# A change to a kernel

A Trainium2 kernel in raw Bass. Each change is traced through the code before it is run; then its result is given, and at the end why.

## The inputs

From the reference program:

~~~python
D_MODEL = 2048
BATCH = 1
SEQ = 256
DEPTH = 1
MLA_HEADS = 16
MLA_QK_DIM = 128
MLA_V_DIM = 128
MLA_Q_RANK = 512
MLA_KV_RANK = 256
IDX_HEADS = 16
IDX_DIM = 64
IDX_TOPK_MAX = 256
Q_BLOCK = 128
GLA_HEADS = 4
GLA_KEY_DIM = D_MODEL // 2
GLA_VAL_DIM = D_MODEL
GLA_GATE_RANK = 16
GLA_GATE_TAU = 16.0
GLA_CHUNK = 64
FFN_HIDDEN = -(-8 * D_MODEL // (3 * 256)) * 256
N_MIXERS = 2
DEEPNORM_ALPHA = (2 * DEPTH) ** 0.25
DEEPNORM_BETA = (8 * DEPTH) ** -0.25
NORM_EPS = 1e-5
kernel_name = "hybrid_dsa_gla_deepnorm"
_drawn_inputs = setup_inputs
def setup_inputs(seed: int = 0) -> dict:
    key = jax.random.key(seed)
    ks = iter(jax.random.split(key, 64))
    def nrm(shape, scale):
        return jax.random.normal(next(ks), shape, jnp.float32) * scale
    def gain(n):
        return 1.0 + nrm((n,), 0.02)
    D, F = D_MODEL, FFN_HIDDEN
    beta = DEEPNORM_BETA
    inp = {"x": nrm((BATCH, SEQ, D), 1.0)}
    inp["l0_w_in"] = nrm((D, MLA_Q_RANK + MLA_KV_RANK + IDX_DIM + IDX_HEADS), D ** -0.5)
    inp["l0_q_norm"] = gain(MLA_Q_RANK)
    inp["l0_kv_norm"] = gain(MLA_KV_RANK)
    inp["l0_w_uq"] = nrm((MLA_Q_RANK, MLA_HEADS * MLA_QK_DIM), MLA_Q_RANK ** -0.5)
    inp["l0_w_qidx"] = nrm((MLA_Q_RANK, IDX_HEADS * IDX_DIM), MLA_Q_RANK ** -0.5)
    inp["l0_w_uk"] = nrm((MLA_HEADS, MLA_QK_DIM, MLA_KV_RANK), MLA_KV_RANK ** -0.5)
    inp["l0_w_uv"] = nrm((MLA_HEADS, MLA_KV_RANK, MLA_V_DIM), MLA_KV_RANK ** -0.5)
    inp["l0_w_out"] = nrm((MLA_HEADS * MLA_V_DIM, D), beta * (MLA_HEADS * MLA_V_DIM) ** -0.5)
    inp["l0_ln1_g"] = gain(D)
    inp["l0_ln1_b"] = nrm((D,), 0.02)
    inp["l0_ffn_gate"] = nrm((D, F), D ** -0.5)
    inp["l0_ffn_up"] = nrm((D, F), D ** -0.5)
    inp["l0_ffn_down"] = nrm((F, D), beta * F ** -0.5)
    inp["l0_ln2_g"] = gain(D)
    inp["l0_ln2_b"] = nrm((D,), 0.02)
    inp["l1_w_in"] = nrm((D, 2 * GLA_KEY_DIM + 2 * GLA_VAL_DIM + GLA_GATE_RANK), D ** -0.5)
    inp["l1_w_gk_up"] = nrm((GLA_GATE_RANK, GLA_KEY_DIM), GLA_GATE_RANK ** -0.5)
    inp["l1_b_gk"] = nrm((GLA_KEY_DIM,), 0.1)
    inp["l1_head_norm"] = gain(GLA_VAL_DIM // GLA_HEADS)
    inp["l1_w_out"] = nrm((GLA_VAL_DIM, D), beta * GLA_VAL_DIM ** -0.5)
    inp["l1_ln1_g"] = gain(D)
    inp["l1_ln1_b"] = nrm((D,), 0.02)
    inp["l1_ffn_gate"] = nrm((D, F), D ** -0.5)
    inp["l1_ffn_up"] = nrm((D, F), D ** -0.5)
    inp["l1_ffn_down"] = nrm((F, D), beta * F ** -0.5)
    inp["l1_ln2_g"] = gain(D)
    inp["l1_ln2_b"] = nrm((D,), 0.02)
    return inp
def setup_inputs(seed=0):
    import zlib
    import numpy as np
    out = dict(_drawn_inputs(seed))
    spreads = {}
    factors = {'l0_q_norm': 5.219,
     'l0_kv_norm': 8.0,
     'l0_ln1_g': 2.674,
     'l0_ln1_b': 2.734,
     'l0_ln2_g': 2.791,
     'l0_ln2_b': 2.75}
    for name, (base, spread) in spreads.items():
        noise = np.random.default_rng([zlib.crc32(name.encode()), seed]).standard_normal(out[name].shape)
        drawn = base * np.exp(spread * noise) if base else spread * noise
        out[name] = __import__('jax').numpy.asarray(drawn.astype(out[name].dtype))
    for name, factor in factors.items():
        out[name] = (out[name] * factor).astype(out[name].dtype)
    return out
~~~

## The kernel

This version passes the check below. Parts that the changes do not touch are left out, as marked.

~~~python
from contextlib import ExitStack
import numpy as np
import concourse.bass as bass
from concourse import mybir
F32 = mybir.dt.float32
F32R = mybir.dt.float32r
ACT = mybir.ActivationFunctionType
ALU = mybir.AluOpType
AX = mybir.AxisListType
P = 128
D = 2048
S = 256
TOK = S // P
KD = D // P
# ... lines 15 to 28 left out
KQ = Q_RANK // P
# ... lines 30 to 37 left out
RAW_ELEMS = 2048
HALF = RAW_ELEMS // 2
RING = 4
IN_COLS = S + W_IN
IN_SLOTS = 7
IN_RING = 3
IN_HELD = 6
# ... lines 45 to 53 left out
R_OUT = R_GROUP + 2 * GROUPS
R_FFN = R_OUT + KD
# ... lines 56 to 64 left out
CHUNKS = D // 512
LAST_PARTS = ((0, 0, 512), (1, 0, 512), (2, 0, 256), (2, 256, 512))
GC = 512
# ... lines 68 to 70 left out
DOWN_K = (2, 1) * 4 + (2, 2) * 8
DOWN_BLOCKS = len(DOWN_K) // 2
# ... lines 73 to 82 left out
FC = 2 * P
TILES = FFN // FC
TILE_HALVES = KD // 2
GU_EARLY = 5
T1_CHUNKS = (2, 3, 0, 1)
# ... lines 88 to 108 stand in the diff
    if k < HIGH_FIRST:
        return (2 * k, 0, S), (2 * k + 1, IN_CUT, IN_COLS)
    return ((k + HIGH_FIRST, 0, IN_COLS),)
def fills(r):
    return (r - R_QIDX) // RING + 1
def layer_kernel(nc, a):
    ctx = ExitStack()
    with ctx:
        def sb(name, shape, dt=F32):
# ... lines 118 to 134 stand in the diff
        small = sb("small", [P, 28])
        row_min = nc.alloc_sbuf_tensor_at("row_min", [P, 2, TOK], F32, offset=base_p5)
        row_sum = nc.alloc_sbuf_tensor_at("row_sum", [P, 2, TOK], F32, offset=base_p5 + 64)
        row_inv = nc.alloc_sbuf_tensor_at("row_inv", [P, 2, TOK], F32, offset=base_p5 + 128)
        diag = nc.alloc_sbuf_tensor_at("diag", [P, P], F32, offset=base_p5)
        def at(base):
            offset = [base]
            def place(name, shape, dt=F32):
                t = nc.alloc_sbuf_tensor_at(name, shape, dt, offset=offset[0])
                offset[0] += int(np.prod(shape[1:])) * 4
                return t
            return place
        place = at(base_a)
# ... lines 148 to 154 left out
        place = at(base_a)
        in_hi = place("in_hi", [P, IN_RING, IN_COLS], F32R)
        in_lo = place("in_lo", [P, IN_RING, IN_COLS], F32R)
        place = at(base_r)
        held_hi = place("held_hi", [P, IN_HELD, IN_COLS], F32R)
        held_lo = place("held_lo", [P, IN_HELD, IN_COLS], F32R)
        place = at(base_a)
        out_hi = place("out_hi", [P, RING, HALF], F32R)
        out_lo = place("out_lo", [P, RING, HALF], F32R)
        place = at(base_r + HEADS * 2 * S * 4)
        gu_hi = place("gu_hi", [P, GU_EARLY, HALF], F32R)
        gu_lo = place("gu_lo", [P, GU_EARLY, HALF], F32R)
        place = at(base_r)
        down_hi = place("down_hi", [P, RING, HALF], F32R)
        down_lo = place("down_lo", [P, RING, HALF], F32R)
        place = at(base_r)
# ... lines 171 to 176 left out
        place = at(base_r)
        more_hi = place("more_hi", [P, 4, HALF], F32R)
        more_lo = place("more_lo", [P, 4, HALF], F32R)
        place = at(base_r + 2 * IN_HELD * IN_COLS * 4)
# ... lines 181 to 188 left out
        masked = place("masked", [P, P])
        rms_g = place("rms_g", [P, KQ + KV])
# ... lines 191 to 198 stand in the diff
        rms_r = small[:, 24:28]
        mean_var = small[:, 12:16]
        eps = small[:, 16:17]
        ln_s = small[:, 18:20]
        ln_r = small[:, 20:22]
# ... lines 204 to 210 stand in the diff
        in_q_lo = sem("in_q_lo")
        table_set = sem("table_set")
# ... lines 213 to 217 left out
        hi_done = sem("hi_done")
        lo_done = sem("lo_done")
        pe_used = sem("pe_used")
# ... lines 221 to 265 left out
        x1_done = sem("x1_done")
# ... lines 267 to 270 left out
        ffn_full = sem("ffn_full")
        ffn_sig = sem("ffn_sig")
        ffn_hid = sem("ffn_hid")
# ... lines 274 to 276 left out
        s_step = sem("s_step")
        s_hi = sem("s_hi")
        s_lo = sem("s_lo")
        t_done = sem("t_done")
        seeded = sem("seeded")
        p5_done = sem("p5_done")
        p5_added = sem("p5_added")
        y_scaled = sem("y_scaled")
        y_done = sem("y_done")
        block = ctx.enter_context(nc.Block())
# ... lines 287 to 293 left out
        w_pairs = a["w_pairs"]
# ... lines 295 to 297 left out
        def used_ffn(i, h):
            n = TILE_HALVES - 1
            return (pe_used, USED_FFN + 3 + n * (i - 1) + h + 1) if h < n else (ffn_full, i + 1)
# ... lines 301 to 335 stand in the diff
        def split_place(v):
            return (more_hi, more_lo) if v in MORE else (w_hi, w_lo)
# ... lines 338 to 349 left out
        def _(sp):
# ... lines 351 to 366 left out
            for g in range(GROUPS):
# ... lines 368 to 370 left out
                if g == 0:
                    sp.dma_start(xn[:], a["x"].rearrange("(t p) d -> p t d", p=P)).then_inc(xn_full, 16)
# ... lines 373 to 376 left out
            sp.wait_ge(pv_full, HEADS)
            rows(ln1_rows, 0, ln1_rows_full)
            for i in range(2):
# ... lines 380 to 429 stand in the diff
                load_down(0, b)
            with sp.Fori(1, COL_GROUPS) as g:
                for b in range(DOWN_BLOCKS):
                    load_down(g, b)
            def store(n, t, c, c0=0, c1=512):
                sp.wait_ge(y_done, n)
                sp.dma_start(a["out"][t * P:(t + 1) * P, c * 512 + c0:c * 512 + c1],
                             xn[:, t, c * 512 + c0:c * 512 + c1]).then_inc(out_done, 16)
# ... lines 438 to 444 left out
        def _(act):
# ... lines 446 to 449 left out
            def hi_in(k):
                slot = k % IN_SLOTS
                for v, c0, c1 in in_parts(k):
# ... lines 453 to 456 left out
                    if k < KD - IN_HELD:
                        if k >= IN_RING:
                            act.wait_ge(pe_used, k - IN_RING + 1)
                        dst = in_hi[:, k % IN_RING, c0:c1]
                    else:
                        dst = held_hi[:, k - KD + IN_HELD, c0:c1]
                    act.activation(dst, raw_in[:, slot, c0:c1], ACT.Copy).then_inc(hi_done, 1)
            def hi_static(v):
                r, half = divmod(v, 2)
# ... lines 466 to 562 left out
            for s in range(HEADS + 4):
# ... lines 564 to 566 left out
                if 3 <= s < HEADS + 3:
                    act.wait_ge(pt_full, s - 2)
                    act.activation(prob_t[:, (s - 3) % 2, :], tp[:, 2, 0:KEYS], ACT.Copy).then_inc(pt_done, 1)
# ... lines 570 to 576 left out
                if s in PIECE_OF:
# ... lines 578 to 589 stand in the diff
                        h % 2, h // 2)
# ... lines 591 to 593 left out
            def hi_static_to(dst, used, r, half):
                if half == 0:
                    act.wait_ge(raw_full[r % RING], 16 * fills(r))
                if used is not None:
                    act.wait_ge(*used)
                act.activation(dst, raw[:, r % RING, half * HALF:(half + 1) * HALF], ACT.Copy).then_inc(hi_done, 1)
# ... lines 600 to 631 left out
            def silu_step(i):
# ... lines 633 to 635 left out
                act.activation(hid[:], banks_of(i)[:, :, 0:FC], ACT.Silu).then_inc(ffn_sig, 1)
            def hid_hi(i):
                act.wait_ge(ffn_turned, i + 1)
                act.activation(hid_of(i, 0), turned, ACT.Copy).then_inc(ffn_hi, 1)
            def tile_1():
                for h in range(TILE_HALVES):
                    used = used_ffn(0, h + RING) if h < RING else used_ffn(1, h - RING)
                    hi_loop(used, fills(R_FFN + h // 2) + 1, h % 2, h // 2)
                    if h == 3:
# ... lines 645 to 708 stand in the diff
                    hid_hi(TILES - 2)
# ... lines 710 to 712 left out
            with act.Fori(1, COL_GROUPS - 1) as g:
                for h in range(len(DOWN_K)):
                    down_half(h, g)
            for h in range(HELD + RING):
# ... lines 717 to 726 stand in the diff
            act.wait_ge(ident_done, 3)
            act.wait_ge(aggr_done, 4)
            act.activation(diag[:], ident[:], ACT.Copy, scale=mean_var[:, 2:3]).then_inc(diag_done, 1)
            sqrt_step(1, 4)
        @block.vector
        def _(dve):
# ... lines 733 to 756 left out
            def lo_static(v):
                r, half = divmod(v, 2)
# ... lines 759 to 833 left out
            for s in range(HEADS + 4):
# ... lines 835 to 856 left out
                if s == 0:
                    dve.wait_ge(lo_done, 2 * R_GROUP + 8)
# ... lines 859 to 862 left out
                if POOL_NORM < s <= HEADS:
                    dve.wait_ge(inv_done, s)
                    dve.wait_ge(prob_done, 2 * (s - 1))
# ... lines 866 to 876 stand in the diff
                if t == 0:
# ... lines 878 to 880 left out
                dve.scalar_tensor_tensor(out=part, in0=part, scalar=ALPHA, in1=acc[:, 2 * (g % 2) + t, :],
                                         op0=ALU.mult, op1=ALU.add).then_inc(res_done, 1)
                dve.wait_ge(res_done, n0 + TOK * g + t + 1)
                dve.bn_stats(stats[:, t, 6 * g:6 * g + 6], part).then_inc(stat_done, 1)
            def lo_to(dst, src_hi, v, slot, half, n=HALF):
                dve.wait_ge(hi_done, v + 1)
                dve.tensor_tensor(dst, raw[:, slot, half * HALF:half * HALF + n], src_hi,
                                  ALU.subtract).then_inc(lo_done, 1)
# ... lines 889 to 915 left out
            def centre(t, c, rows_, scaled):
                part = xn[:, t, c * 512:(c + 1) * 512]
# ... lines 918 to 977 left out
            def gate_up(i):
                dve.wait_ge(ffn_sig, i + 1)
                dve.tensor_tensor(hid[:], hid[:], banks_of(i)[:, :, FC:2 * FC], ALU.mult).then_inc(ffn_hid, 1)
            def hid_lo(i):
                dve.wait_ge(ffn_hi, i + 1)
                dve.tensor_tensor(hid_of(i, 1), turned, hid_of(i, 0), ALU.subtract).then_inc(ffn_lo, 1)
            def tile_1():
                for h in range(TILE_HALVES):
                    lo_loop(V_FFN + TILE_HALVES + h, h % 2, h // 2)
                    if h == 3:
# ... lines 988 to 1036 stand in the diff
            for g in range(COL_GROUPS):
                for h in range(len(DOWN_K)):
# ... lines 1039 to 1052 stand in the diff
            dve.scalar_tensor_tensor(out=acc[:, 3, :], in0=xn[:, 1, 3 * GC:4 * GC], scalar=ALPHA, in1=acc[:, 3, :],
                                     op0=ALU.mult, op1=ALU.add).then_inc(res_done, 1)
# ... lines 1055 to 1068 left out
            part = xn[:, 1, 3 * GC:4 * GC]
# ... lines 1070 to 1082 left out
        def _(pool):
# ... lines 1084 to 1102 left out
            def lo_pool(v):
                pool.wait_ge(hi_done, v + 1)
                pool.wait_ge(lo_done, v)
                w = v % RING
                pool.tensor_tensor(more_lo[:, w, :], raw[:, v // 2 % RING, v % 2 * HALF:(v % 2 + 1) * HALF],
                                   more_hi[:, w, :], ALU.subtract).then_inc(lo_done, 1)
# ... lines 1109 to 1111 left out
            for s in range(POOL_NORM):
                pool.wait_ge(inv_done, s + 1)
                for t, cols, n in blocks:
# ... lines 1115 to 1133 stand in the diff
        @block.tensor
        def _(pe):
# ... lines 1136 to 1416 left out
            def turn_hid(i):
                pe.wait_ge(ffn_hid, i + 1)
                if i > 0:
                    pe.wait_ge(ffn_lo, i)
                for c in range(2):
                    for t in range(TOK):
                        last = pe.transpose(turned[:, c, t * P:(t + 1) * P], hid[:, t, c * P:(c + 1) * P], ident[:])
                last.then_inc(ffn_turned, 1)
            def tile_1():
                for h in range(TILE_HALVES):
# ... lines 1427 to 1436 left out
                    last.then_inc(*((pe_used, 1) if h < TILE_HALVES - 1 else (ffn_full, 1)))
            def factor(q, what, x):
                if what[0] == "s":
                    return s_t[:, x, int(what[1]) - 1, q, :]
# ... lines 1441 to 1471 stand in the diff
                pe.wait_ge(seeded, 3 * p - 2)
                strassen(p, 2, "s2", u, False)
                strassen(p, 3, "a12", first[:, 0, :], False)
                pe.wait_ge(seeded, 3 * p - 1)
                strassen(p, 4, "s3", u, False)
# ... lines 1477 to 1490 stand in the diff
            for p in range(1, PAIRS):
                pair(p)
# ... lines 1493 to 1532 left out
            for c in range(CHUNKS - 1):
                pe.matmul(acc[:, c, :], diag[:], ln2_rows[:, 0, c * 512:(c + 1) * 512], start=False, stop=True,
                          skip_group_check=True).then_inc(shift_full, 1)
_OUT = ((1, S, D), "float32")
def kernel(**inputs):
# ... lines 1538 to 1545 left out
    uk = w["l0_w_uk"].reshape(GROUPS, GH, HD, KV, P).transpose(0, 4, 1, 3, 2).reshape(GROUPS, P, -1)
    uv = w["l0_w_uv"].reshape(GROUPS, GH, KV, P, HD).transpose(0, 3, 2, 1, 4).reshape(GROUPS, P, -1)
# ... lines 1548 to 1555 stand in the diff
        "w_qidx": k_tiles(w["l0_w_qidx"], P).reshape(2, 4, P, -1).transpose(0, 2, 1, 3).reshape(2, P, -1),
        "w_uq": uq,
# ... lines 1558 to 1564 stand in the diff
    }
# ... lines 1566 to 1576 left out
~~~

## The check

Each version is built for the chip and then run in the instruction-level simulator with its race detector on. The run must end, and the outputs must be finite and agree with the reference within bounds. A version can fail by a data race, a semaphore race, a deadlock, NaN or inf, wrong values, a read of memory that it has not written, or a refusal by the build. The simulator fills memory that was never written with NaN and refuses most reads of bytes that still belong to an earlier tile.

## Change 1, to the kernel above

~~~diff
--- before.py
+++ after.py
@@ -88,21 +88,27 @@
 T1_HALVES = (4, 5, 6, 7, 0, 1, 2, 3)
 USED_FFN = KD - 1 + (OUT_HALVES - 1) * COL_GROUPS
 PAIRS = TILES // 2
-QUADS = 2
-PAIR_K = 2 * QUADS
+QUADS = 4
 B11, B21, B12, B22 = range(4)
+T1, T3, T2, T4 = range(4)
 S1, S2, S3, S4 = range(4)
+GROUPS_OF = (None, 1) + (2,) * (PAIRS - 2)
 PRODUCTS = 7
-PLAIN = (KD - PAIR_K) // 2
-PAIR_HALVES = PRODUCTS + 2 * PLAIN
-PAIR_RING = 3
-PLAIN_LOADS = PLAIN
-PAIR_SIGNALS = PAIR_HALVES - 2
+PLAIN_SLOTS = 4
+def products(p):
+    return PRODUCTS * GROUPS_OF[p]
+def plain_halves(p):
+    return KD - 4 * GROUPS_OF[p]
+def halves(p):
+    return products(p) + plain_halves(p)
 V_FFN = 2 * R_FFN
 V_PAIRS = V_FFN + 2 * TILE_HALVES
-V_DOWN = V_PAIRS + PAIR_HALVES * (PAIRS - 1)
+V_PAIR = (None,) + tuple(V_PAIRS + sum(halves(q) for q in range(1, p)) for p in range(1, PAIRS + 1))
+V_DOWN = V_PAIR[PAIRS]
 USED_PAIRS = USED_FFN + 3 + TILE_HALVES - 1
-USED_DOWN = USED_PAIRS + PAIR_SIGNALS * (PAIRS - 1)
+USED_DOWN = USED_PAIRS + V_DOWN - V_PAIRS - 2 * (PAIRS - 1)
+PLAIN_BEFORE = (None,) + tuple(sum(plain_halves(q) for q in range(1, p)) for p in range(1, PAIRS + 1))
+T_BEFORE = (None,) + tuple(4 * sum(GROUPS_OF[1:p]) for p in range(1, PAIRS))
 DOWN_POS = V_DOWN % RING
 AFTER_IN = {R_QIDX: IN_SPLITS - 3, R_QIDX + 1: IN_SPLITS - 2, R_QIDX + 2: IN_SPLITS, R_QIDX + 3: IN_SPLITS}
 def in_parts(k):
@@ -118,17 +124,18 @@
             return ctx.enter_context(nc.sbuf_tensor(name, shape, dt))
         def sem(name):
             return ctx.enter_context(nc.semaphore(name))
-        raw = sb("raw", [P, PAIR_RING + QUADS, RAW_ELEMS])
+        raw = sb("raw", [P, PLAIN_SLOTS // 2 + QUADS, RAW_ELEMS])
         w_hi = sb("w_hi", [P, RING, HALF], F32R)
         w_lo = sb("w_lo", [P, RING, HALF], F32R)
         base_a = nc.sbuf_base
         act_t = sb("act_t", [P, KD, 2, S], F32R)
         base_r = nc.sbuf_base
         hid_t = sb("hid_t", [P, KF, 2, S], F32R)
+        base_x = nc.sbuf_base
         xn = sb("xn", [P, TOK, D])
+        s_t = nc.alloc_sbuf_tensor_at("s_t", [P, 2, 4, QUADS, P], F32R, offset=base_x)
         ident = sb("ident", [P, P])
         hid = sb("hid", [P, TOK, FC])
-        s_t = sb("s_t", [P, 2, 4, QUADS, P], F32R)
         base_p5 = nc.sbuf_base
         p5_s = sb("p5_s", [P, 2 * FC])
         stats = sb("stats", [P, TOK, COL_GROUPS * 6])
@@ -191,8 +198,8 @@
         ln1_rows = at(base_r + (KF * 2 * S - 2 * D) * 4)("ln1_rows", [P, 2, D])
         ln2_rows = at(base_a)("ln2_rows", [P, 2, D])
         place = at(base_r + (KF * 2 * S - 2 * D) * 4)
-        x1_t = place("x1_t", [P, QUADS, 2, S])
-        s_sum = place("s_sum", [P, 4, QUADS, P])
+        x1_t = place("x1_t", [P, 2, 2, 2, S])
+        s_sum = place("s_sum", [P, 2, 4, 2, P])
         ssq = small[:, 0:4]
         rms_v = small[:, 4:8]
         rstd4 = small[:, 8:12]
@@ -204,7 +211,11 @@
         table_in = sb("table_in", [P, 2])
         acc = ctx.enter_context(nc.psum_tensor("acc", [P, 4, 512], F32))
         tp = ctx.enter_context(nc.psum_tensor("tp", [P, 4, 512], F32))
-        raw_full = [sem(f"raw_full{i}") for i in range(PAIR_RING + QUADS)]
+        raw_full = [sem(f"raw_full{i}") for i in range(RING)]
+        plain_full = [sem(f"plain_full{i}") for i in range(PLAIN_SLOTS)]
+        quad_full = [sem(f"quad_full{i}") for i in range(QUADS)]
+        x1_stored = sem("x1_stored")
+        x1_back = sem("x1_back")
         in_first = [sem(f"in_first{i}") for i in range(IN_EARLY)]
         in_full = [sem(f"in_full{i}") for i in range(IN_SLOTS)]
         in_q_hi = sem("in_q_hi")
@@ -301,35 +312,44 @@
         def hid_of(i, x):
             tile = hid_flat[:, bass.ds(i * 4 * S, 4 * S)].rearrange("p (c x s) -> p c x s", c=2, x=2)
             return tile[:, :, x, :]
-        def used_pair(p, n):
-            base = USED_PAIRS + PAIR_SIGNALS * (p - 1)
-            if n in (PRODUCTS + PLAIN - 1, PAIR_HALVES - 1):
-                return ffn_full, 2 * p + (1 if n < PAIR_HALVES - 1 else 2)
-            return pe_used, base + n + (1 if n < PRODUCTS + PLAIN else 0)
-        def before_pair(p, n):
-            if n >= RING:
-                return used_pair(p, n - RING)
-            return used_ffn(1, TILE_HALVES - RING + n) if p == 1 else used_pair(p - 1, PAIR_HALVES - RING + n)
+        def used_half(v):
+            n = v - V_PAIRS
+            if n < 0:
+                return used_ffn(1, TILE_HALVES + n)
+            ends = 0
+            for p in range(1, PAIRS):
+                for m, end in ((1, V_PAIR[p] + products(p) + plain_halves(p) // 2 - 1), (2, V_PAIR[p + 1] - 1)):
+                    if v == end:
+                        return ffn_full, 2 * p + m
+                    ends += v > end
+            return pe_used, USED_PAIRS + n + 1 - ends
         def v_pair(p, n):
-            return V_PAIRS + PAIR_HALVES * (p - 1) + n
-        def plain_fill(p, n):
-            return fills(R_FFN + RING + n % PAIR_RING) + 2 * (p - 1) + n // PAIR_RING + 1
+            return V_PAIR[p] + n
+        def plain_v(m):
+            p = next(q for q in range(1, PAIRS) if m < PLAIN_BEFORE[q + 1])
+            return v_pair(p, products(p) + m - PLAIN_BEFORE[p])
+        def quad_slots(p):
+            return range(QUADS - 2 * GROUPS_OF[p], QUADS)
         def quad_fill(p, q):
-            return (fills(R_FFN + RING + PAIR_RING) if q == 0 else 0) + p
+            return sum(q in quad_slots(n) for n in range(1, p + 1))
+        def down_slot(b):
+            return (b + 2) % RING
         def down_fill(b):
-            slot = b % RING
-            last = plain_fill(PAIRS - 1, PAIR_RING + slot) if slot < PAIR_RING else quad_fill(PAIRS - 1, 0)
-            return last + b // RING + 1
+            return fills(R_FFN + RING + down_slot(b)) + b // RING + 1
         def banks_of(i):
             if i == 0:
                 return acc[:, 0:2, :]
             if i % 2 == 0:
                 return acc[:, 2:4, :]
             return acc[:, 0:2, :] if i // 2 % 2 == 1 else tp[:, 0:2, :]
-        def quad(block):
-            return raw[:, PAIR_RING:PAIR_RING + QUADS, block * 512:(block + 1) * 512]
+        def quad(p, g, block):
+            q = PLAIN_SLOTS // 2 + quad_slots(p)[2 * g]
+            return raw[:, q:q + 2, block * 512:(block + 1) * 512]
+        def plain_raw(m):
+            n = m % PLAIN_SLOTS
+            return raw[:, n // 2, n % 2 * HALF:(n % 2 + 1) * HALF]
         def by_quad(w):
-            return w.rearrange("p (q e) -> p q e", q=QUADS)
+            return w.rearrange("p (q e) -> p q e", q=2)
         def used_down(g, h):
             n = len(DOWN_K) - 1
             return (pe_used, USED_DOWN + n * g + h + 1) if h < n else (acc_full, M_DOWN + g + 1)
@@ -380,50 +400,57 @@
                 for j in range(RING):
                     load(R_FFN + RING * i + j, j, RAW_ELEMS,
                          w_gu_rows[i * P:(i + 1) * P, j * RAW_ELEMS:(j + 1) * RAW_ELEMS])
-            def load_quads(p):
-                if p > 1:
-                    sp.wait_ge(lo_done, v_pair(p - 1, PRODUCTS))
-                for q in range(QUADS):
-                    if p == 1 and q == 0:
-                        sp.wait_ge(lo_done, V_FFN + 2 * TILE_HALVES)
-                    sp.dma_start(raw[:, PAIR_RING + q, :],
-                                 w_pairs[p - 1][:, q * RAW_ELEMS:(q + 1) * RAW_ELEMS])\
-                      .then_inc(raw_full[PAIR_RING + q], 16)
+            def load_quad(p, n):
+                q = quad_slots(p)[n]
+                if p == 1:
+                    pass
+                elif p == 2 and q < 2:
+                    sp.wait_ge(lo_done, V_FFN + TILE_HALVES + 2 * (PLAIN_SLOTS // 2 + q) + 2)
+                else:
+                    sp.wait_ge(lo_done, v_pair(p - 1, products(p - 1)))
+                sp.dma_start(raw[:, PLAIN_SLOTS // 2 + q, :], w_pairs[p - 1][:, n * RAW_ELEMS:(n + 1) * RAW_ELEMS])\
+                  .then_inc(quad_full[q], 16)
             def load_plain(p, n):
-                if n >= PAIR_RING:
-                    sp.wait_ge(lo_done, v_pair(p, PRODUCTS + 2 * (n - PAIR_RING) + 2))
-                elif p > 1:
-                    sp.wait_ge(lo_done, v_pair(p - 1, PRODUCTS + 2 * (n + PAIR_RING) + 2))
+                m = PLAIN_BEFORE[p] + n
+                if m < PLAIN_SLOTS:
+                    sp.wait_ge(lo_done, V_FFN + TILE_HALVES + m + 1)
                 else:
-                    sp.wait_ge(lo_done, V_FFN + TILE_HALVES + 2 * n + 2)
-                e0 = (QUADS + n) * RAW_ELEMS
-                sp.dma_start(raw[:, n % PAIR_RING, :], w_pairs[p - 1][:, e0:e0 + RAW_ELEMS])\
-                  .then_inc(raw_full[n % PAIR_RING], 16)
-            for p in range(1, PAIRS):
-                if p == 1:
-                    load_plain(p, 0)
-                    load_plain(p, 1)
-                    load_plain(p, 2)
-                    load_quads(p)
-                else:
-                    for n in range(PAIR_RING):
-                        load_plain(p, n)
-                if p < PAIRS - 1:
-                    load_quads(p + 1)
-                for n in range(PAIR_RING, PLAIN_LOADS):
-                    load_plain(p, n)
+                    sp.wait_ge(lo_done, plain_v(m - PLAIN_SLOTS) + 1)
+                e0 = 2 * GROUPS_OF[p] * RAW_ELEMS + n * HALF
+                sp.dma_start(plain_raw(m), w_pairs[p - 1][:, e0:e0 + HALF]).then_inc(plain_full[m % PLAIN_SLOTS], 16)
             def load_down(g, b):
                 k0, k1 = DOWN_K0[2 * b], DOWN_K0[2 * b] + DOWN_K[2 * b] + DOWN_K[2 * b + 1]
-                slot, n = b % RING, DOWN_BLOCKS * g + b
-                if isinstance(g, int) and n < RING:
-                    n_pair = PRODUCTS if slot == PAIR_RING else PRODUCTS + 2 * (slot + PAIR_RING) + 2
-                    sp.wait_ge(lo_done, v_pair(PAIRS - 1, n_pair))
+                slot, n = down_slot(b), DOWN_BLOCKS * g + b
+                if isinstance(g, int) and n < 2:
+                    sp.wait_ge(lo_done, v_pair(PAIRS - 1, products(PAIRS - 1)))
+                elif isinstance(g, int) and n < RING:
+                    sp.wait_ge(lo_done, V_DOWN - PLAIN_SLOTS + 2 * slot + 2)
                 else:
                     sp.wait_ge(lo_done, V_DOWN + 2 * (n - RING) + 2)
                 sp.dma_start(raw[:, slot, 0:(k1 - k0) * GC],
                              w_down_rows[bass.ds(g * P, P), k0 * GC:k1 * GC]).then_inc(raw_full[slot], 16)
-            for b in range(RING):
+            load_quad(1, 0)
+            load_quad(1, 1)
+            for n in range(PLAIN_SLOTS):
+                load_plain(1, n)
+            sp.wait_ge(x1_done, TOK * CHUNKS)
+            sp.dma_start(a["out"].rearrange("(t p) d -> p t d", p=P), xn[:]).then_inc(x1_stored, 16)
+            for p in range(1, PAIRS):
+                if p > 1:
+                    for n in range(PLAIN_SLOTS):
+                        load_plain(p, n)
+                for n in range(PLAIN_SLOTS, plain_halves(p)):
+                    load_plain(p, n)
+                    if p < PAIRS - 1:
+                        if n - PLAIN_SLOTS < QUADS:
+                            load_quad(p + 1, n - PLAIN_SLOTS)
+                    elif n - PLAIN_SLOTS < 2:
+                        load_down(0, n - PLAIN_SLOTS)
+            for b in range(2, RING):
                 load_down(0, b)
+            sp.wait_ge(x1_stored, 16)
+            sp.wait_ge(*used_half(v_pair(PAIRS - 1, products(PAIRS - 1))))
+            sp.dma_start(xn[:], a["out"].rearrange("(t p) d -> p t d", p=P)).then_inc(x1_back, 16)
             sp.wait_ge(ffn_full, TILES)
             rows(ln2_rows, 2, ln2_rows_full)
             for b in range(RING, DOWN_BLOCKS):
@@ -578,12 +605,12 @@
                     take_piece(PIECE_OF[s])
                 if s in SPLIT_OF:
                     hi_static(SPLIT_OF[s])
-            def hi_loop(used, raw_count, half, slot, n=HALF, first=None, shift=0):
+            def hi_loop(used, raw_count, half, slot, n=HALF, first=None):
                 first = half * n if first is None else first
                 if half == 0:
                     act.wait_ge(raw_full[slot], 16 * raw_count)
                 act.wait_ge(*used)
-                act.activation(w_hi[:, (2 * slot + half + shift) % RING, 0:n], raw[:, slot, first:first + n],
+                act.activation(w_hi[:, (2 * slot + half) % RING, 0:n], raw[:, slot, first:first + n],
                                ACT.Copy).then_inc(hi_done, 1)
             def out_half(h, g):
                 hi_loop(used_out(g, h - 4) if h >= 4 else used_out(g - 1, h + 4), fills(R_OUT + h // 2) + g,
@@ -645,64 +672,74 @@
                         silu_step(0)
                     if h == 6:
                         hid_hi(0)
-                        act.wait_ge(s_step, 5)
-                        act.activation(s_t[:, 0, :, :, :], s_sum[:], ACT.Copy).then_inc(s_hi, 1)
-            def hi_product(p, n, block):
-                act.wait_ge(*before_pair(p, n))
-                act.activation(by_quad(w_hi[:, v_pair(p, n) % RING, :]), quad(block),
-                               ACT.Copy).then_inc(hi_done, 1)
+                        factors_hi(0)
+            def factors_hi(g):
+                act.wait_ge(x1_stored, 16)
+                act.wait_ge(s_step, 5 * g + 5)
+                act.activation(s_t[:, 0, :, 2 * g:2 * g + 2, :], s_sum[:, g, :, :, :], ACT.Copy).then_inc(s_hi, 1)
+            SOURCE = (B11, B11, B11, B21, B12, B22, B21)
+            SUM_OF = {1: T1, 2: T2, 4: T3, 6: T4}
+            def hi_product(p, n, g):
+                v = v_pair(p, GROUPS_OF[p] * n + g)
+                if n == 0:
+                    for q in quad_slots(p)[2 * g:2 * g + 2]:
+                        act.wait_ge(quad_full[q], 16 * quad_fill(p, q))
+                elif n in SUM_OF:
+                    act.wait_ge(t_done, T_BEFORE[p] + GROUPS_OF[p] * SUM_OF[n] + g + 1)
+                act.wait_ge(*used_half(v - RING))
+                act.activation(by_quad(w_hi[:, v % RING, :]), quad(p, g, SOURCE[n]), ACT.Copy).then_inc(hi_done, 1)
             def hi_plain(p, h):
-                n, slot = PRODUCTS + h, h // 2 % PAIR_RING
-                if h % 2 == 0:
-                    act.wait_ge(raw_full[slot], 16 * plain_fill(p, h // 2))
-                act.wait_ge(*before_pair(p, n))
-                act.activation(w_hi[:, v_pair(p, n) % RING, :], raw[:, slot, h % 2 * HALF:(h % 2 + 1) * HALF],
-                               ACT.Copy).then_inc(hi_done, 1)
+                m = PLAIN_BEFORE[p] + h
+                v = v_pair(p, products(p) + h)
+                act.wait_ge(plain_full[m % PLAIN_SLOTS], 16 * (m // PLAIN_SLOTS + 1))
+                act.wait_ge(*used_half(v - RING))
+                act.activation(w_hi[:, v % RING, :], plain_raw(m), ACT.Copy).then_inc(hi_done, 1)
             def seed(p, n, dst, sign):
-                act.wait_ge(*used_pair(p, n))
+                act.wait_ge(*used_half(v_pair(p, GROUPS_OF[p] * (n + 1) - 1)))
                 act.activation(dst, banks_of(2 * p + 1)[:, 1, :], ACT.Copy, scale=sign).then_inc(seeded, 1)
             def hi_pair(p):
                 first, second = banks_of(2 * p), banks_of(2 * p + 1)
-                for q in range(QUADS):
-                    act.wait_ge(raw_full[PAIR_RING + q], 16 * quad_fill(p, q))
-                hi_product(p, 0, B11)
-                act.wait_ge(t_done, 4 * (p - 1) + 1)
-                hi_product(p, 1, B11)
-                act.wait_ge(t_done, 4 * (p - 1) + 3)
-                hi_product(p, 2, B11)
-                hi_product(p, 3, B21)
-                act.wait_ge(ffn_hid, 2 * p - 1)
-                seed(p, 0, first[:, 0, :], 1.0)
-                hi_product(p, 4, B12)
-                hi_product(p, 5, B22)
-                if p > 1:
-                    act.wait_ge(p5_added, 2 * (p - 1))
-                act.wait_ge(*used_pair(p, 1))
-                act.activation(p5_s[:], tp[:, 2, :], ACT.Copy).then_inc(p5_done, 1)
-                seed(p, 2, second[:, 0, :], -1.0)
-                act.wait_ge(t_done, 4 * p)
-                hi_product(p, 6, B21)
-                hi_plain(p, 0)
-                seed(p, 4, first[:, 1, :], 1.0)
-                for h in range(1, 2 * PLAIN):
-                    hi_plain(p, h)
-                    if h == 3:
+                G, n_products = GROUPS_OF[p], products(p)
+                seeds = {G + 3: (0, first[:, 0, :], 1.0), 3 * G + 3: (2, second[:, 0, :], -1.0),
+                         5 * G + 3: (4, first[:, 1, :], 1.0)}
+                for j in range(halves(p)):
+                    if j in seeds:
+                        if j == G + 3:
+                            act.wait_ge(ffn_hid, 2 * p - 1)
+                        seed(p, *seeds[j])
+                    if j == 2 * G + 4:
+                        if p > 1:
+                            act.wait_ge(p5_added, 2 * (p - 1))
+                        act.wait_ge(*used_half(v_pair(p, 2 * G - 1)))
+                        act.activation(p5_s[:], tp[:, 2, :], ACT.Copy).then_inc(p5_done, 1)
+                    if j < n_products:
+                        hi_product(p, j // G, j % G)
+                    else:
+                        hi_plain(p, j - n_products)
+                    if j == 5:
                         if p > 1:
                             hid_hi(2 * p - 2)
                         silu_step(2 * p - 1)
-                    if h == 9:
+                    if j == 5 * G + 4:
                         hid_hi(2 * p - 1)
+                    if j == n_products + plain_halves(p) // 2 + 3:
                         silu_step(2 * p)
+                    if p == 1 and j == n_products + 6:
+                        factors_hi(1)
             tile_1()
             for p in range(1, PAIRS):
                 hi_pair(p)
             def down_half(h, g):
                 n = len(DOWN_K)
                 used = used_down(g, h - 4) if h >= 4 else \
-                    used_pair(PAIRS - 1, PAIR_HALVES - RING + h) if isinstance(g, int) and g == 0 else \
+                    used_half(V_DOWN - RING + h) if isinstance(g, int) and g == 0 else \
                     used_down(g - 1, h + n - 4)
-                hi_loop(used, down_fill(h // 2) + DOWN_BLOCKS // RING * g, h % 2, h // 2 % RING,
-                        n=DOWN_K[h] * GC, first=h % 2 * HALF, shift=DOWN_POS)
+                slot = down_slot(h // 2)
+                if h % 2 == 0:
+                    act.wait_ge(raw_full[slot], 16 * (down_fill(h // 2) + DOWN_BLOCKS // RING * g))
+                act.wait_ge(*used)
+                act.activation(w_hi[:, (h + DOWN_POS) % RING, 0:DOWN_K[h] * GC],
+                               raw[:, slot, h % 2 * HALF:h % 2 * HALF + DOWN_K[h] * GC], ACT.Copy).then_inc(hi_done, 1)
             for h in range(len(DOWN_K)):
                 down_half(h, 0)
                 if h == 4:
@@ -717,10 +754,10 @@
                 down_half(h, COL_GROUPS - 1)
             for h in range(HELD + RING, len(DOWN_K)):
                 if h % 2 == 0:
-                    act.wait_ge(raw_full[h // 2 % RING],
+                    act.wait_ge(raw_full[down_slot(h // 2)],
                                 16 * (down_fill(h // 2) + DOWN_BLOCKS // RING * (COL_GROUPS - 1)))
                 act.activation(down_hi[:, h - HELD - RING, 0:DOWN_K[h] * GC],
-                               raw[:, h // 2 % RING, h % 2 * HALF:h % 2 * HALF + DOWN_K[h] * GC],
+                               raw[:, down_slot(h // 2), h % 2 * HALF:h % 2 * HALF + DOWN_K[h] * GC],
                                ACT.Copy).then_inc(hi_done, 1)
             load_table(ACT.Sqrt)
             sqrt_step(0, 3)
@@ -866,11 +903,10 @@
                     for t, cols in blocks:
                         dve.tensor_scalar(prob[:, (s - 1) % 3, cols], prob[:, (s - 1) % 3, cols],
                                           row_inv[:, s % 2, t:t + 1], None, ALU.mult).then_inc(prob_done, 1)
-            def lo_loop(v, half, slot, n=HALF, first=None, shift=0):
-                first = half * n if first is None else first
+            def lo_loop(v, half, slot):
                 dve.wait_ge(hi_done, v + 1)
-                h = (2 * slot + half + shift) % RING
-                dve.tensor_tensor(w_lo[:, h, 0:n], raw[:, slot, first:first + n], w_hi[:, h, 0:n],
+                h = (2 * slot + half) % RING
+                dve.tensor_tensor(w_lo[:, h, :], raw[:, slot, half * HALF:(half + 1) * HALF], w_hi[:, h, :],
                                   ALU.subtract).then_inc(lo_done, 1)
             def residual(g, t, m0, n0):
                 part = xn[:, t, g * GC:(g + 1) * GC]
@@ -988,49 +1024,54 @@
                         gate_up(0)
                     if h == 6:
                         hid_lo(0)
-            def lo_product(p, n, block):
-                v = v_pair(p, n)
+            LOW_OF = (B11, B11, B11, B21, B12, B22, B21)
+            def lo_product(p, n, g):
+                v = v_pair(p, GROUPS_OF[p] * n + g)
                 dve.wait_ge(hi_done, v + 1)
-                dve.tensor_tensor(by_quad(w_lo[:, v % RING, :]), quad(block), by_quad(w_hi[:, v % RING, :]),
+                dve.tensor_tensor(by_quad(w_lo[:, v % RING, :]), quad(p, g, LOW_OF[n]),
+                                  by_quad(w_hi[:, v % RING, :]), ALU.subtract).then_inc(lo_done, 1)
+            def lo_plain(p, h):
+                v = v_pair(p, products(p) + h)
+                dve.wait_ge(hi_done, v + 1)
+                dve.tensor_tensor(w_lo[:, v % RING, :], plain_raw(PLAIN_BEFORE[p] + h), w_hi[:, v % RING, :],
                                   ALU.subtract).then_inc(lo_done, 1)
-            def lo_plain(p, h):
-                v = v_pair(p, PRODUCTS + h)
-                dve.wait_ge(hi_done, v + 1)
-                dve.tensor_tensor(w_lo[:, v % RING, :],
-                                  raw[:, h // 2 % PAIR_RING, h % 2 * HALF:(h % 2 + 1) * HALF],
-                                  w_hi[:, v % RING, :], ALU.subtract).then_inc(lo_done, 1)
-            def t_sum(dst, x, y):
-                dve.tensor_tensor(quad(dst), quad(x), quad(y), ALU.add).then_inc(t_done, 1)
+            def t_sum(p, g, dst, x, y):
+                dve.tensor_tensor(quad(p, g, dst), quad(p, g, x), quad(p, g, y), ALU.add).then_inc(t_done, 1)
+            def hid_chores(p, j):
+                if j == 5:
+                    if p > 1:
+                        hid_lo(2 * p - 2)
+                    gate_up(2 * p - 1)
+                if j == 5 * GROUPS_OF[p] + 4:
+                    hid_lo(2 * p - 1)
+                if j == products(p) + plain_halves(p) // 2 + 3:
+                    gate_up(2 * p)
             def lo_pair(p):
                 second = banks_of(2 * p + 1)
-                lo_product(p, 0, B11)
-                t_sum(B11, B11, B12)
-                t_sum(B12, B12, B22)
-                lo_product(p, 1, B11)
-                t_sum(B11, B11, B22)
-                lo_product(p, 2, B11)
-                lo_product(p, 3, B21)
-                t_sum(B21, B11, B21)
-                lo_product(p, 4, B12)
-                lo_product(p, 5, B22)
-                lo_product(p, 6, B21)
-                for h in range(2 * PLAIN):
+                groups = range(GROUPS_OF[p])
+                for n in range(PRODUCTS):
+                    for g in groups:
+                        lo_product(p, n, g)
+                        if n == 0:
+                            t_sum(p, g, B11, B11, B12)
+                        if n == 3:
+                            t_sum(p, g, B21, B11, B21)
+                        hid_chores(p, GROUPS_OF[p] * n + g)
+                    for g in groups:
+                        if n == 0:
+                            t_sum(p, g, B12, B12, B22)
+                        if n == 1:
+                            t_sum(p, g, B11, B11, B22)
+                for h in range(plain_halves(p)):
                     lo_plain(p, h)
-                    if h == 3:
-                        if p > 1:
-                            hid_lo(2 * p - 2)
-                        gate_up(2 * p - 1)
-                    if h == 4:
+                    hid_chores(p, products(p) + h)
+                    if h == 2:
                         dve.wait_ge(p5_done, p)
-                        dve.wait_ge(*used_pair(p, 5))
+                        dve.wait_ge(*used_half(v_pair(p, 6 * GROUPS_OF[p] - 1)))
                         dve.tensor_tensor(second[:, 0, :], p5_s[:], second[:, 0, :], ALU.add).then_inc(p5_added, 1)
                         dve.wait_ge(seeded, 3 * p)
                         dve.tensor_tensor(second[:, 1, :], p5_s[:], second[:, 1, :],
                                           ALU.subtract).then_inc(p5_added, 1)
-                    if h == 9:
-                        hid_lo(2 * p - 1)
-                    if h == 10:
-                        gate_up(2 * p)
             tile_1()
             for p in range(1, PAIRS):
                 lo_pair(p)
@@ -1039,14 +1080,17 @@
                     v, n = V_DOWN + len(DOWN_K) * g + h, DOWN_K[h] * GC
                     if g == COL_GROUPS - 1 and h >= HELD + RING:
                         b = h - HELD - RING
-                        lo_to(down_lo[:, b, 0:n], down_hi[:, b, 0:n], v, h // 2 % RING, h % 2, n)
+                        lo_to(down_lo[:, b, 0:n], down_hi[:, b, 0:n], v, down_slot(h // 2), h % 2, n)
                     else:
-                        lo_loop(v, h % 2, h // 2 % RING, n=n, first=h % 2 * HALF, shift=DOWN_POS)
+                        w = (h + DOWN_POS) % RING
+                        lo_to(w_lo[:, w, 0:n], w_hi[:, w, 0:n], v, down_slot(h // 2), h % 2, n)
                     if g == 0 and h == 4:
                         hid_lo(TILES - 2)
                         gate_up(TILES - 1)
                     if g == 0 and h == 10:
                         hid_lo(TILES - 1)
+                    if g == 1 and h == 2:
+                        dve.wait_ge(x1_back, 16)
                     if g > 0 and h in (2, 4):
                         residual(g - 1, h // 2 - 1, M_DOWN, TOK * COL_GROUPS)
             dve.wait_ge(*used_down(COL_GROUPS - 1, HELD - 1))
@@ -1115,19 +1159,23 @@
                     pool.tensor_scalar(prob[:, s % 3, cols], prob[:, s % 3, cols],
                                        row_inv[:, (s + 1) % 2, t:t + 1], None, ALU.mult).then_inc(prob_done, 1)
             pool.wait_ge(xt_lo, TOK * CHUNKS)
-            first_k = act_t[:, 0:PAIR_K, :, :].rearrange("p (q k) x s -> p q k x s", q=QUADS)
-            pool.tensor_tensor(x1_t[:], first_k[:, :, :, 0, :], first_k[:, :, :, 1, :], ALU.add).then_inc(s_step, 1)
-            a11, a12 = x1_t[:, :, 0, 0:P], x1_t[:, :, 1, 0:P]
-            a21, a22 = x1_t[:, :, 0, P:S], x1_t[:, :, 1, P:S]
-            pool.wait_ge(s_step, 1)
-            pool.tensor_tensor(s_sum[:, S1, :, :], a21, a22, ALU.subtract).then_inc(s_step, 1)
-            pool.tensor_tensor(s_sum[:, S3, :, :], a11, a21, ALU.subtract).then_inc(s_step, 1)
-            pool.wait_ge(s_step, 3)
-            pool.tensor_tensor(s_sum[:, S2, :, :], s_sum[:, S1, :, :], a11, ALU.subtract).then_inc(s_step, 1)
-            pool.wait_ge(s_step, 4)
-            pool.tensor_tensor(s_sum[:, S4, :, :], a12, s_sum[:, S2, :, :], ALU.add).then_inc(s_step, 1)
-            pool.wait_ge(s_hi, 1)
-            pool.tensor_tensor(s_t[:, 1, :, :, :], s_sum[:], s_t[:, 0, :, :, :], ALU.subtract).then_inc(s_lo, 1)
+            for g in range(2):
+                if g == 1:
+                    pool.wait_ge(lo_done, v_pair(1, products(1)))
+                k = act_t[:, 4 * g:4 * g + 4, :, :].rearrange("p (q k) x s -> p q k x s", q=2)
+                x1, s_g = x1_t[:, g, :, :, :], s_sum[:, g, :, :, :]
+                pool.tensor_tensor(x1, k[:, :, :, 0, :], k[:, :, :, 1, :], ALU.add).then_inc(s_step, 1)
+                a11, a12, a21, a22 = x1[:, :, 0, 0:P], x1[:, :, 1, 0:P], x1[:, :, 0, P:S], x1[:, :, 1, P:S]
+                pool.wait_ge(s_step, 5 * g + 1)
+                pool.tensor_tensor(s_g[:, S1, :, :], a21, a22, ALU.subtract).then_inc(s_step, 1)
+                pool.tensor_tensor(s_g[:, S3, :, :], a11, a21, ALU.subtract).then_inc(s_step, 1)
+                pool.wait_ge(s_step, 5 * g + 3)
+                pool.tensor_tensor(s_g[:, S2, :, :], s_g[:, S1, :, :], a11, ALU.subtract).then_inc(s_step, 1)
+                pool.wait_ge(s_step, 5 * g + 4)
+                pool.tensor_tensor(s_g[:, S4, :, :], a12, s_g[:, S2, :, :], ALU.add).then_inc(s_step, 1)
+                pool.wait_ge(s_hi, g + 1)
+                pool.tensor_tensor(s_t[:, 1, :, 2 * g:2 * g + 2, :], s_g, s_t[:, 0, :, 2 * g:2 * g + 2, :],
+                                   ALU.subtract).then_inc(s_lo, 1)
             pool.wait_ge(ffn_turned, TILES)
             pool.affine_select(out=ident[:], in_=ident[:], compare_op=ALU.not_equal, fill=-1.0, base=0,
                                pattern=[[-1, P]], channel_multiplier=1).then_inc(ident_done, 1)
@@ -1441,31 +1489,37 @@
                 t, k = int(what[1]) - 1, int(what[2]) - 1
                 return act_t[:, 2 * q + k, x, t * P:(t + 1) * P]
             def strassen(p, n, what, out, start):
-                v = v_pair(p, n)
-                pe.wait_ge(lo_done, v + 1)
-                for q in range(QUADS):
-                    for x, part in ((0, w_hi), (0, w_lo), (1, w_hi)):
-                        last = pe.matmul(out, factor(q, what, x), part[:, v % RING, q * GC:(q + 1) * GC],
-                                         start=(start and (q, x) == (0, 0) and part is w_hi),
-                                         stop=((q, x) == (QUADS - 1, 1)), skip_group_check=not start)
-                last.then_inc(pe_used, 1)
+                for g in range(GROUPS_OF[p]):
+                    v = v_pair(p, GROUPS_OF[p] * n + g)
+                    if v == v_pair(p, 1) and p > 1:
+                        turn_hid(2 * p - 2)
+                    pe.wait_ge(lo_done, v + 1)
+                    for n_q in range(2):
+                        for x, part in ((0, w_hi), (0, w_lo), (1, w_hi)):
+                            end = (g, n_q, x) == (GROUPS_OF[p] - 1, 1, 1)
+                            last = pe.matmul(out, factor(2 * g + n_q, what, x),
+                                             part[:, v % RING, n_q * GC:(n_q + 1) * GC],
+                                             start=(start and (g, n_q, x) == (0, 0, 0) and part is w_hi),
+                                             stop=end, skip_group_check=not start)
+                    last.then_inc(pe_used, 1)
             def plain(p, h, out):
-                n = PRODUCTS + h
-                v, k0 = v_pair(p, n), PAIR_K + 2 * (h % PLAIN)
+                tile, n = divmod(h, plain_halves(p) // 2)
+                v, k0 = v_pair(p, products(p) + h), 4 * GROUPS_OF[p] + 2 * n
+                end = n == plain_halves(p) // 2 - 1
                 pe.wait_ge(lo_done, v + 1)
                 for m in range(2):
                     for t in range(TOK):
                         for x, part in ((0, w_hi), (0, w_lo), (1, w_hi)):
                             last = pe.matmul(out[:, t, :], act_t[:, k0 + m, x, t * P:(t + 1) * P],
                                              part[:, v % RING, m * GC:(m + 1) * GC], start=False,
-                                             stop=((h % PLAIN, m, x) == (PLAIN - 1, 1, 1)), skip_group_check=True)
-                last.then_inc(*((ffn_full, 1) if h % PLAIN == PLAIN - 1 else (pe_used, 1)))
+                                             stop=(end and (m, x) == (1, 1)), skip_group_check=True)
+                last.then_inc(*((ffn_full, 1) if end else (pe_used, 1)))
             def pair(p):
                 first, second = banks_of(2 * p), banks_of(2 * p + 1)
                 u, p5 = second[:, 1, :], tp[:, 2, :]
                 pe.wait_ge(ffn_hid, max(1, 2 * p - 2))
                 strassen(p, 0, "a11", u, True)
-                pe.wait_ge(s_lo, 1)
+                pe.wait_ge(s_lo, min(p, 2))
                 if p > 1:
                     pe.wait_ge(p5_done, p - 1)
                 strassen(p, 1, "s1", p5, True)
@@ -1477,14 +1531,13 @@
                 strassen(p, 5, "s4", second[:, 0, :], False)
                 pe.wait_ge(seeded, 3 * p)
                 strassen(p, 6, "a22", first[:, 1, :], False)
-                for h in range(PLAIN):
-                    if h == 0 and p > 1:
-                        turn_hid(2 * p - 2)
-                    if h == 5:
+                n = plain_halves(p) // 2
+                for h in range(n):
+                    if h == 0:
                         turn_hid(2 * p - 1)
                     plain(p, h, first)
                 pe.wait_ge(p5_added, 2 * p)
-                for h in range(PLAIN, 2 * PLAIN):
+                for h in range(n, 2 * n):
                     plain(p, h, second)
             first_tile()
             tile_1()
@@ -1548,8 +1601,12 @@
     gate, up = (w[n].reshape(D, TILES, FC) for n in ("l0_ffn_gate", "l0_ffn_up"))
     gu = k_tiles(np.stack([gate, up], axis=2).reshape(D, 2 * FFN), 2 * FC)
     later = gu[2:].reshape(PAIRS - 1, 2, P, KD, 2 * FC)
-    quads = later[:, :, :, 0:PAIR_K].reshape(PAIRS - 1, 2, P, QUADS, 2, 2 * FC).transpose(0, 2, 3, 1, 4, 5)
-    plain = later[:, :, :, PAIR_K:].transpose(0, 2, 1, 3, 4).reshape(PAIRS - 1, P, -1)
+    w_pairs = []
+    for p in range(1, PAIRS):
+        n_k = 4 * GROUPS_OF[p]
+        quads = later[p - 1][:, :, 0:n_k].reshape(2, P, n_k // 2, 2, 2 * FC).transpose(1, 2, 0, 3, 4)
+        plain = later[p - 1][:, :, n_k:].transpose(1, 0, 2, 3)
+        w_pairs.append(np.concatenate([quads.reshape(P, -1), plain.reshape(P, -1)], axis=1))
     arrays = {
         "x": x,
         "x_w": np.concatenate([x.T.reshape(KD, P, S), w["l0_w_in"].reshape(KD, P, W_IN)], axis=2),
@@ -1558,7 +1615,7 @@
         "w_ukv": np.concatenate([uk, uv], axis=2),
         "w_out": k_tiles(w["l0_w_out"], GC),
         "w_gu": gu[0:2],
-        "w_pairs": np.concatenate([quads.reshape(PAIRS - 1, P, -1), plain], axis=2),
+        "w_pairs": np.stack(w_pairs),
         "w_down": k_tiles(w["l0_ffn_down"], GC),
         "rms_g_t": np.concatenate([w["l0_q_norm"].reshape(KQ, P), w["l0_kv_norm"].reshape(KV, P)]).T,
         "ln_rows": np.stack([w["l0_ln1_g"], w["l0_ln1_b"], w["l0_ln2_g"], w["l0_ln2_b"]]),
~~~

### Trace

1. Hunks in order.
- Constants: QUADS 4, per-pair `GROUPS_OF`, and the tables `V_PAIR`, `PLAIN_BEFORE`, `T_BEFORE`.
- Allocation: `raw` goes from 5 to 6 slots, and `s_t` is placed over `xn`. `x1_t` and `s_sum` double. New semaphores are `plain_full`, `quad_full`, `x1_stored`, `x1_back`.
- Helpers: `used_half`, `plain_v`, `quad_slots`, `down_slot`, `quad`, `plain_raw`.
- SP: half-slot plain loads, separate quad loads, `xn` stored to `out` and read back.
- ACT: `factors_hi`, `hi_product`, and `hi_pair` as one loop over j. The down weights use `down_slot`.
- DVE: group loops, `hid_chores`, and a wait on `x1_back`.
- Pool: two groups of sums.
- PE: `strassen` loops over groups, and `turn_hid` moves.
- Host: per-pair weight packing.

2. Sizes. FFN = 5632, so TILES = 22 and PAIRS = 11. `raw` grows by 8192 bytes per partition. The old `s_t` took 2*4*2*128*4 = 8192 and leaves its own place, so `base_p5` stays put. The new `s_t` is 2*4*4*128*4 = 16384 bytes, exactly `xn`'s 2*2048*4. `x1_t` is 8192 and `s_sum` 8192, together the 16384 bytes of the `hid_t` tail. Space closes.

3. Who else owns the tail? Among others, it is hid tiles 18 to 21 and `ln1_rows`. `s_sum` now covers the second row of `ln1_rows`, which the old layout did not reach. Pool writes only after `pool.wait_ge(xt_lo, TOK * CHUNKS)`, when the normalised x1 has been turned. The hid tiles are first written at pair 10 (`hid_hi(18)`), after the sums have been consumed for pair 2. It closes on the printed lines; the body of `centre` is left out.

4. Counts. Pair 1: 7 products + 12 plain = 19. Pairs 2..10: 14 + 8 = 22. `V_DOWN` = V_PAIRS + 217. Each pair signals `ffn_full` twice, hence `- 2 * (PAIRS - 1)`. `used_half(V_PAIRS)` gives USED_PAIRS+1. For v = V_PAIRS+12 (7+6-1) it gives `ffn_full` 3, and PE's `end` at n = 5 posts exactly that. V_PAIRS+13 gives USED_PAIRS+14-1, which is right. V_PAIRS-1 maps to `used_ffn(1, 7)`, `ffn_full` 2. The counts agree.

5. Raw slots. Quads of pair 1 go to raw 4, 5: `quad_slots(1)` = 2..3 plus 2. Only the old second quad used slot 4 and slot 5 is new, so no earlier wait is lost. Pair 2's quads 0, 1 overwrite raw 2, 3 after lo of tile 1 halves 5 and 7: V_FFN+8+2*2+2 is the count through half 5. Quads 2, 3 wait `v_pair(1, 7)`, all products of pair 1. The final T4 read is also done by then, since lo of product 6 follows a hi that waited `t_done` for T4. Plain m uses half m%4 of raw 0, 1. m<4 waits tile 1's half m; later ones wait `plain_v(m - 4) + 1`. `plain_full` and `quad_full` each count one slot, so `16 * (m // 4 + 1)` and `quad_fill` (q = 0 gives p-1, q = 2 gives p) are exact.

6. Down loads. Blocks 0, 1 go to raw 2, 3 after the products of pair 10. Blocks 2, 3 go to raw 0, 1 after V_DOWN-2 and V_DOWN. Total plains 12+9*8 = 84 divide by 4, so the last four sit in halves 0..3 as assumed. `raw_full` then counts from `fills(R_FFN + RING + slot)`, the tile 1 fill, as no plain or quad load touches it now. 12 blocks divide by 4, so the map holds for every g. The w index `(h + DOWN_POS) % RING` equals the old one, because 2*(h//2 % 4)+h%2 is h mod 8.

7. Sums in place. For G = 2 DVE posts T1 as 1, 2, T3 as 3, 4, T2 as 5, 6, T4 as 7, 8. With `T1, T3, T2, T4 = range(4)`, ACT's wait for product 2 group 0 is 2*2+0+1 = 5, for product 4 it is 3, for product 6 it is 7. Does T2 read a stale T1 on DVE, since the Trainium skill (VectorE) says the drain does not make a same-engine read-after-write safe? `lo_product(p, 1, g)` first waits `hi_done`, whose ACT copy waited T1's `t_done`; T4 is covered likewise through product 2. It closes.

8. ACT loop, G = 2. Seeds at j = 5, 9, 13 wait for halves 1, 5, 9, the same conditions that hi of that j needs. p5 at j = 8 waits half 3. PE cannot need a seed before ACT can give it: products through v = 3 need only hi 0..3, and product 2 (v = 4) needs the seed at j = 5, before which hi 0..4 are issued. For G = 1 seeds are at 4, 6, 8 and p5 at 6, with the same margins.

9. Deadlock through `turn_hid(2p-2)`, now before v = 1? It waits `ffn_hid` 2p-1, posted by `gate_up(2p-2)` at j = 21 of the previous pair (16 for pair 1), and `ffn_lo` 2p-2 from j = 14 (9 for pair 1). `silu_step(2p-2)` at j = 21 follows hi 21, which waited half 17, the end of that tile. At j = 5 of pair p, `hid_hi(2p-2)` waits the turn, which is before v = 1, and hi 5 already needs v = 1 used. `hid_hi(2p-1)` at j = 14 waits the turn at plain h = 0, which needs the seed at j = 13. No cycle.

10. PSUM. `turn_hid` now sits inside the product-0 group. Does it clear bits there? `u` is bank 1 of `acc` or `tp`, `p5` is `tp` bank 2; `turned`'s declaration is left out, yet old `turn_hid` calls ran amid live plain accumulation, so it likely has a bank of its own. Only the first matmul of product 0 has `start`; the second group adds. Seeding of `first` waits `ffn_hid` 2p-1, after both readers of tile 2p-2. DVE's p5 sums wait product 5 and all seeds; plain halves of the second tile wait `p5_added`.

11. `xn` under `s_t`. SP stores after `x1_done` 8; ACT writes `s_t` after `x1_stored` 16 and `s_step` 5, and the latter follows `xt_lo`, hence the transposes. SP reaches the store after plain 3, which needs only tile 1's lo 3, while ACT waits at h = 6, so no hang. Read-back waits `x1_stored` and PE's first plain half of pair 10, after every `s_t` read; PE had itself waited `s_lo` 2, which covers the Pool and ACT writes. DVE waits `x1_back` at g = 1, h = 2, directly before the first `residual`. The last `out` stores wait `y_done`, which follows. The completion semaphore is the order that the Trainium skill (DMA) requires for a read of DMA-written bytes.

12. Factors. Pool group 1 covers act_t 4..7; `factor` reads 2q+k for q = 2, 3, the same tiles. `factors_hi(1)` at j = 13 of pair 1 follows lo of all seven products, so Pool's wait is met. PE waits `s_lo` min(p, 2). Operands are SBUF with three free dims at most, legal for Pool.

13. Host. Quads are P, q, tile, k, 512, so blocks are B11, B21, B12, B22. Plains are P, tile, k, giving 16-4G halves. Each pair totals 16384 elements, so `np.stack` works. PE's k0 + m, with k0 = 4G+2n, ends at 15.

14. `lo_loop` lost `n`, `first`, `shift`; the printed callers pass three arguments, and other callers are left out.

15. Forecast: no fault follows from the printed lines. The riskiest access is `s_t` over live `xn`, closed by `act.wait_ge(x1_stored, 16)` on the way in and the `used_half` and `x1_back` waits on the way out. The version should pass, with residual doubt about the left-out lines.

Verdict before the run: it passes the check (chance of passing: 83 in 100).

### Result

The version passed the check.

## Why change 1 passed

A near version deadlocked:

~~~text
DeadlockException: Deadlock detected!
simulate(): machine quiescent with 11 timeline(s) still parked — deadlock:
  Core 0: ACT waits for PE, PE waits for ACT.
  The program has branches, so an instruction said to be still to come may never run.
  Core 0: ACT is stuck at I-1219 (Activation, kernel.py:666): ffn_turned (Sem187) is 1 and must be >= 2. PE I-5736 (Matmult, kernel.py:1471) would add 1, but comes 11 instructions after I-5724, where PE is stuck; 20 more instructions would add to it.
[cut]
~~~

From that version to this one:

~~~diff
--- before.py
+++ after.py
@@ -721,5 +721,5 @@
                             hid_hi(2 * p - 2)
                         silu_step(2 * p - 1)
-                    if j == n_products - 1:
+                    if j == 5 * G + 4:
                         hid_hi(2 * p - 1)
                     if j == n_products + plain_halves(p) // 2 + 3:
@@ -1043,5 +1043,5 @@
                         hid_lo(2 * p - 2)
                     gate_up(2 * p - 1)
-                if j == products(p) - 1:
+                if j == 5 * GROUPS_OF[p] + 4:
                     hid_lo(2 * p - 1)
                 if j == products(p) + plain_halves(p) // 2 + 3:
~~~

The riskiest place is the order on ACT in pair 1, where `GROUPS_OF` is 1. PE issues `turn_hid(2 * p - 1)` only at the first plain half, after `pe.wait_ge(seeded, 3 * p)` and product 6. The third seed that this wait needs is issued by ACT at j = 5G+3 = 8. `if j == 5 * G + 4:` puts `hid_hi(2 * p - 1)` at j = 9, so the seed is already given. That seed itself waits only for product 4, so nothing circles back.

The near version tested `j == n_products - 1`, which is j = 6 in pair 1. ACT then waits for the turn of tile 1 two trips before its own seed. The message shows this: ACT stuck with `ffn_turned` 1 where 2 is needed, and PE stuck 11 instructions before the one that would add it. PE's wait is not named; it is likely the one on `seeded` before product 6.

With G = 2 the old test gives j = 13, and the seed of j = 13 is issued before the product, so the later pairs have no such cycle (not run). The DVE hunk moves `hid_lo` in step; ACT's order alone closes the cycle. The rule comes from the code: one engine's stream runs in order, so the seed must precede the wait that depends on it.

On a chip. No chip run of this version is shown, and a pass in the simulator leaves that open.

The trace in hindsight. The forecast was right. Steps 8 and 9 decided it. Step 8 gives the seeds of pair 1 as 4, 6 and 8; step 9 names the deciding dependence, "waits the turn at plain h = 0, which needs the seed at j = 13", but spells it out only for G = 2. The same order in pair 1, chore 9 after seed 8, was left to the reader's sum. Steps 3, 10 and 14 rested on left-out lines: the body of `centre`, the place of `turned`, and other callers of `lo_loop`. The pass settles those three doubts for the simulator only.

To carry over. When a loop with one body serves pairs of different group counts, work out each chore's trip for every count, and check that no engine waits on another engine's step before issuing the seed that this step needs.
